# A change to a kernel

A Trainium2 kernel in raw Bass. Each change is traced through the code before it is run; then its result is given, and at the end why.

## The inputs

From the reference program:

~~~python
D_MODEL = 1024
BATCH = 1
SEQ = 256
DEPTH = 1
CHUNK = 64
EPS = 1e-6
NEG_BIG = -1e30
HG_HEADS = 8
HG_DK = 128
HG_DV = 128
HG_QK = HG_HEADS * HG_DK
HG_W = HG_HEADS * HG_DV
ML_HEADS = 4
ML_DQK = 128
ML_DV = 256
ML_CONV = 4
ML_QK = ML_HEADS * ML_DQK
ML_W = ML_HEADS * ML_DV
MB_HEADS = 16
MB_P = 64
MB_GROUPS = 4
MB_N = 128
MB_CONV = 4
MB_W = MB_HEADS * MB_P
MB_CONV_DIM = MB_W + 2 * MB_GROUPS * MB_N
D_FF = 2816
FFN_CONV = 3
N_BRANCH = 3
IN_SPLITS = (HG_QK, HG_QK, HG_W, HG_W,
             2 * ML_QK, ML_W, 2 * ML_HEADS, ML_W,
             MB_W, MB_CONV_DIM, MB_HEADS,
             N_BRANCH * D_MODEL)
N_IN = sum(IN_SPLITS)
DEPTH_2 = 2
GRID_W = 64
CTX_LEN = 256
A_WIDTH = D_MODEL // 4
A_GROUPS = 4
A_GDIM = A_WIDTH // A_GROUPS
CHUNK_2 = 128
B_HEAD_DIM = 64
B_HEADS = (D_MODEL // 2) // B_HEAD_DIM
B_KV_HEADS = B_HEADS // 4
B_WIDTH = B_HEADS * B_HEAD_DIM
WINDOW = 128
BLOCK = 128
C_V_DIM = 64
C_QK_DIM = C_V_DIM // 2
C_HEADS = (D_MODEL // 4) // C_V_DIM
def setup_inputs(seed=0):
    out = dict(first_inputs(seed))
    for name, value in second_inputs(seed + 1).items():
        if name != "x":
            out[name + "_2"] = value
    return out
def setup_inputs(seed=0):
    import zlib
    import numpy as np
    out = dict(_drawn_inputs(seed))
    spreads = {}
    factors = {'hg_norm_g': 3.815,
     'ml_conv_b': 8.0,
     'ml_norm_g': 4.073,
     'mb_conv_b': 4.33,
     'ffn_conv_b': 4.489,
     'b_ada_2': 4.096,
     'norm1_g_2': 8.0,
     'norm2_g_2': 8.0,
     'a_bs_2': 8.0,
     'b_qnorm_2': 8.0,
     'b_knorm_2': 8.0,
     'b_sink_2': 8.0,
     'c_qnorm_2': 8.0,
     'c_knorm_2': 8.0,
     'c_lam_2': 8.0,
     'c_subln_2': 64.0,
     'conv_b_2': 8.0}
    for name, (base, spread) in spreads.items():
        noise = np.random.default_rng([zlib.crc32(name.encode()), seed]).standard_normal(out[name].shape)
        drawn = base * np.exp(spread * noise) if base else spread * noise
        out[name] = jnp.asarray(drawn.astype(out[name].dtype))
    for name, factor in factors.items():
        out[name] = (out[name] * factor).astype(out[name].dtype)
    return out
~~~

## The kernel

This version passes the check below. Parts that the changes do not touch are left out, as marked.

~~~python
from contextlib import ExitStack, contextmanager
import numpy as np
import concourse.bass as bass
from concourse import mybir
F32 = mybir.dt.float32
F32R = mybir.dt.float32r
U8 = mybir.dt.uint8
ALU = mybir.AluOpType
ACT = mybir.ActivationFunctionType
AX = mybir.AxisListType
P = 128
D = 1024
DT = D // P
# ... lines 14 to 53 left out
class Core:
# ... lines 55 to 72 left out
    def phase(self):
        yield self.block
# ... lines 75 to 101 left out
    def split_low(self, eng, g, by):
        c = self.place(g)
        if c is None or self.stream[c][1] != by:
            return
        for i, piece in enumerate(self.pieces(c)):
            eng.wait_ge(self.high_ready.handle, 2 * g + i + 1)
            eng.tensor_tensor(self.low[:, g % 2, piece], self.ring[:, c % RING, piece],
                              self.high[:, g % 2, piece].bitcast(F32), ALU.subtract).then_inc(*self.low_ready[self.stream[c][1]].one())
# ... lines 110 to 148 left out
    for _ in range(n):
# ... lines 150 to 156 left out
        self.core, self.cond, self.select, self.bias, self.result, self.sums = core, cond, select, bias, result, sums
# ... lines 158 to 160 left out
        core, slot = self.core, self.core.ring[:, c % RING, :].rearrange("p (k n) -> p k n", k=DT)
# ... lines 162 to 184 left out
        core, g = self.core, n // self.TOGETHER
# ... lines 186 to 203 left out
        self.core, self.bias, self.result = core, bias, result
# ... lines 205 to 207 left out
        core, slot = self.core, self.core.ring[:, c % RING, :].rearrange("p (j k) -> p j k", j=2)
# ... lines 209 to 228 left out
    def __init__(self, core, name, X, H, streams, ident, bank, idle=None, between=(0, 0, 0)):
        self.core, self.X, self.H, self.streams, self.ident, self.bank = core, X, H, streams, ident, bank
# ... lines 231 to 239 left out
        self.before = {id(x): x.total for x in [self.squared, self.summed, self.rooted, self.turned, self.spread_out, self.folded]
                       + self.valued + self.highed + self.lowed}
# ... lines 242 to 258 left out
        core = self.core
# ... lines 260 to 272 left out
        core = self.core
# ... lines 274 to 285 left out
        core = self.core
# ... lines 287 to 292 left out
        core, per = self.core, self.n // len(biases)
# ... lines 294 to 302 left out
        core = self.core
# ... lines 304 to 427 left out
class AttentionAhead(Hook):
    def __init__(self, core, i, adaM, pv, rows=None):
        self.core, self.i, self.adaM, self.pv, self.rows = core, i, adaM, pv, rows
# ... lines 431 to 437 left out
    def dve(self, dve, link, n):
        core, nc, pv, lamc, scratch = self.core, self.core.nc, self.pv, self.core.lam, self.core.lam[:, 4:]
# ... lines 440 to 445 left out
        if n == (1 if self.i == 0 else 6):
            gains = core.mod_gains
# ... lines 448 to 453 left out
            if self.i == 0:
                fcol = pv("final", DT).rearrange("p a b -> p (a b)")
                link(nc.vector.tensor_tensor(core.first_weight, fcol, fcol, ALU.mult))
                link(nc.vector.tensor_scalar(core.first_weight, core.first_weight, EPS, None, ALU.add))
                link(nc.vector.tensor_tensor(core.first_gain, fcol, gains[:, 0, :, 0], ALU.mult))
# ... lines 459 to 464 left out
    def __init__(self, core, out, X, written):
        self.core, self.out, self.X, self.written, self.stored = core, out, X, written, core.sig("output_stored")
    def sp(self, sp, t):
        sp.wait_ge(*self.written.at(t + 1))
        sp.dma_start(self.out[t * P:(t + 1) * P, :], self.X[:, t, 0:S]).then_inc(*self.stored.dma())
class BranchNorm:
    def __init__(self, core, b, src, gain, gate, roots, per_root, Y):
        self.core, self.b, self.src, self.gain, self.gate, self.roots, self.per, self.Y = core, b, src, gain, gate, roots, per_root, Y
        self.root0 = (0, 4, 6)[b]
        self.squared, self.summed, self.rooted, self.valued, self.high, self.low = (core.sig("branch_" + n) for n in (
            "squared", "summed", "rooted", "valued", "high_ready", "low_ready"))
    def square(self, act, p):
        flat = self.src[:, 2 * p:2 * p + 2, :]
        out = self.core.norm_sq[:, p, :].rearrange("p (a b) -> p a b", a=2)
        self.core.nc.scalar.activation(out, flat, ACT.Square).then_inc(*self.squared.one())
    def sums(self, pe, p, bank):
        nc, psum, sq = self.core.nc, self.core.psum, self.core.norm_sq
        pe.wait_ge(*self.squared.at(4 * self.b + p + 1))
        if self.per == 1:
            mm = nc.tensor.matmul(psum[:, bank, :], self.core.ones[:, :], sq[:, p, :], start=True, stop=True)
        else:
            for i in range(2):
                mm = nc.tensor.matmul(psum[:, bank, p % 2 * S:(p % 2 + 1) * S], self.core.ones[:, :], sq[:, p, i * S:(i + 1) * S],
                                      start=(i == 0), stop=(i == 1), skip_group_check=True)
        mm.then_inc(*self.summed.one())
    def root(self, act, r, bank):
        act.wait_ge(*self.summed.at(4 * self.b + (r + 1) * self.per))
        self.core.nc.scalar.activation(self.roots[r], self.core.psum[:, bank, :], ACT.Sqrt, scale=1.0 / (P * self.per),
                                       bias=self.core.eps[:, 0:1]).then_inc(*self.rooted.one())
    def reciprocal(self, dve, link, r):
        dve.wait_ge(*self.rooted.at(self.root0 + r + 1))
        link(self.core.nc.vector.reciprocal(self.roots[r], self.roots[r]))
    def value(self, dve, link, p):
        nc, r = self.core.nc, p // self.per
        for i in range(2):
            t = 2 * p + i
            o = i * S if self.per == 1 else p % 2 * S
            ins = nc.vector.scalar_tensor_tensor(self.src[:, t, :], self.src[:, t, :], self.gain(t), self.roots[r][:, o:o + S],
                                                 ALU.mult, ALU.mult)
        if self.gate is not None:
            link(ins)
            pair = self.src[:, 2 * p:2 * p + 2, :]
            ins = nc.vector.tensor_tensor(pair, pair, self.gate[:, 2 * p:2 * p + 2, :], ALU.mult)
        ins.then_inc(*self.valued.one())
    def part_high(self, act, p):
        act.wait_ge(*self.valued.at(4 * self.b + p + 1))
        self.core.nc.scalar.activation(self.Y[0][:, 2 * p:2 * p + 2, :], self.src[:, 2 * p:2 * p + 2, :], ACT.Copy)\
            .then_inc(*self.high.one())
    def part_low(self, dve, p):
        dve.wait_ge(*self.high.at(4 * self.b + p + 1))
        self.core.nc.vector.tensor_tensor(self.Y[1][:, 2 * p:2 * p + 2, :], self.src[:, 2 * p:2 * p + 2, :],
                                          self.Y[0][:, 2 * p:2 * p + 2, :].bitcast(F32), ALU.subtract).then_inc(*self.low.one())
def pack_columns(items):
    at, n = {}, 0
    for name, w in items:
        at[name] = (n, w)
        n += w
    return at, n
PARS = [("norm1", DT), ("hg_norm", 1), ("ml_w", 4 * DT), ("ml_b", DT), ("ml_norm", 2), ("mb_w", 4 * 16),
        ("mb_b", 16), ("mb_norm", DT), ("norm2", DT), ("ff_w", 3 * 44), ("ff_b", 44), ("final", DT), ("mb_d", DT),
        ("gate_i", 1), ("gate_f", 1), ("dt_bias", 1), ("a_log", 1), ("cond", 2 * DT)]
for _i in range(LAYERS):
    PARS += [(f"{n}{_i}", w) for n, w in (
        ("norm1_", DT), ("norm2_", DT), ("b_ada", N_ADA), ("cw", 132), ("cb", 44), ("a_bs", 4),
        ("gain_b", 128), ("gain_c", 64), ("subln", 64), ("sink", 8), ("lam", 128))]
PAR_AT, PAR_N = pack_columns(PARS)
CONS = [("ident", P), ("causal", P), ("window", 2 * BANK), ("cos_b", 2 * 64), ("sin_b", 2 * 64),
        ("cos_c", 2 * 32), ("sin_c", 2 * 32)]
CON_AT, CON_N = pack_columns(CONS)
SMALL = [L for L in LEVELS if L <= 16]
LEV_N = (len(SMALL) + 1) * 32
def build(nc, a, out):
    with ExitStack() as ctx:
        core = Core(nc, ctx)
        sb, sig = core.sbuf, core.sig
# ... lines 540 to 559 stand in the diff
            return par[:, o:o + n]
        def pv(name, a_):
            o, w = PAR_AT[name]
            return par[:, o:o + w].rearrange("p (a b) -> p a b", a=a_)
        def cn(name, i=0, n=None):
            o, w = CON_AT[name]
            return con[:, o + i:o + i + (w if n is None else n)]
        def view(o, a_, b_):
            assert o + a_ * b_ <= HYBRID, (o, a_, b_)
            return core.arena[:, o:o + a_ * b_].rearrange("p (a b) -> p a b", a=a_)
        ident = cn("ident")
        causal = cn("causal")
        stream, counts = core.stream, [0, 0]
        NM = N_ADA * P // UNIT
        def modulation_slot():
            layer = 0 if counts[0] < NM else 1
            stream.append(((a["w_ada_2"], a["w_ada_rows"])[layer][counts[layer]], None))
            counts[layer] += 1
        def add(name, idx, low, first, rides=()):
            for i, n in enumerate(idx):
                stream.append((a[name][n], low if i else first))
                if i in rides:
                    modulation_slot()
        w_in_at = {"q": 0, "f": 4, "v": 8, "g": 12, "ml_qk": 16, "ml_v": 20, "ml_o": 24, "z": 28, "xbc": 32,
                   "gate0": 40, "gate1": 44, "gate2": 48}
        for n, (name, u) in enumerate(PLACES):
            src = a["w_in"][w_in_at[name] + u] if name in w_in_at else a["w_" + name][u]
            stream.append((src, "pool" if name in LOW_BY_POOL and n != 1 else "dve"))
            if n in RIDES:
                modulation_slot()
# ... lines 590 to 596 stand in the diff
                for half in range(2):
                    add("w_up_2", range(up0 + FFH * half, up0 + FFH * (half + 1)), "dve", "pool", ROW_RIDES[f"up{half}"])
                    add("w_down_2", range(down0 + half, down0 + 2 * DT, 2), "dve", "dve", ROW_RIDES[f"down{half}"])
            else:
                add("w_up_2", range(up0, up0 + FFT), "dve", "pool")
                add("w_down_2", range(down0, down0 + 2 * DT), "dve", "dve")
        assert counts == [NM, NM]
        with nc.Block() as core.block:
            x_ready = [sig(f"stream_ready_{half}") for half in range(2)]
            par_ready, const_set = sig("parameters_ready"), sig("constants_set")
            @core.block.sync
            def _(sp):
                for half in range(2):
                    sp.dma_start(X[:, 4 * half:4 * half + 4, 0:S], a["x"].rearrange("(k p) t -> p k t", p=P)[:, 4 * half:4 * half + 4, :])\
                        .then_inc(*x_ready[half].dma())
                o_, w_ = CON_AT["ident"]
                sp.dma_start(con[:, o_:o_ + w_], a["con"][:, o_:o_ + w_]).then_inc(*sig("identity_ready").dma())
                core.load(sp, 0)
                sp.dma_start(par[:, :], a["par"]).then_inc(*par_ready.dma())
            @core.block.vector
            def _(dve):
                nc.vector.memset(core.ones[:, :], 1.0)
                spread = [(1 - 0.8 + 0.6 * float(np.exp(-0.3 * i))) ** -2 for i in range(LAYERS)]
                for c, factor in enumerate([1.0, EPS, 64.0, 32.0] + spread):
                    nc.vector.memset(core.eps[:, c:c + 1], EPS * factor)
                nc.vector.memset(cond[:, :, :], 0.0).then_inc(*const_set.one())
            @contextmanager
            def arena(name):
                with nc.sbuf_tensor(name, [P, HYBRID], F32) as core.arena:
                    yield
                core.arena = None
            mod = Modulation(core, cond, select[:, :], pv("b_ada0", N_ADA), adaM[0][:, :, :], mod_sums)
            rows = RowModulation(core, pv("b_ada1", N_ADA), adaM[1])
            norm2 = TokenNorm(core, "second", X, H, [Stream(0, lambda t: pr("norm2", t), None, core.norm_sq)], ident, 3, 7, (3, 3, 6))
            with arena("arena_hybrid"):
                hybrid_block(core, a, X, H, pr, pv, cn, con, view, ident, causal, small, mod, norm2)
            def norms_of(i):
                gains, rt = core.mod_gains, core.norm_rt[:, :].rearrange("p (a b) -> p a b", a=4)
                shift = lambda s_: lambda t: adaM[i][:, t, s_:s_ + 1]
                ctx = Stream(1, lambda t: gains[:, 0, t, 1:2], shift(1), core.norm_sq)
                if i == 0:
                    own = Stream(0, lambda t: core.first_gain[:, t:t + 1], shift(0), rt, core.first_weight)
                    return (TokenNorm(core, "stream", X, H, [own, Stream(0, None, None, rt, own=False)], ident, 6),
                            TokenNorm(core, "context", X, H, [ctx], ident, 7))
                return TokenNorm(core, "stream", X, H, [ctx, Stream(0, lambda t: gains[:, 0, t, 0:1], shift(0), rt)], ident, 6, 7, (4, 3, 7)), None
            written = sig("proj_bank_free")
            xnorm, cnorm = norms_of(0)
            feed_forward(core, "1", X, H, S, norm2, lambda k, t: pr("ff_w", k * 44 + t), lambda t: pr("ff_b", t), 2,
                         lambda i, ps: nc.vector.tensor_tensor(X[:, i, 0:S], ps[:, 0:S], X[:, i, 0:S], ALU.add),
                         (4, 5, 6, 0, 1, 2, 7, 3), {}, sig("unit_done"), (2, 3, 4, 5, 0, 1),
                         [[NormBehind(xnorm, written, {4 * p + 3: p for p in range(4)}), ContextAhead(cnorm, core.eps[:, 0:1]),
                           AttentionAhead(core, 0, adaM[0], pv)]])
            for i in range(LAYERS):
                last = i == LAYERS - 1
                T = S if last else 2 * S
                def residual(part):
                    def f(n_, ps, only=None):
                        for s_ in only or range(T // S):
                            ins = nc.vector.scalar_tensor_tensor(X[:, n_, s_ * S:(s_ + 1) * S], ps[:, s_ * S:(s_ + 1) * S],
                                                                 adaM[i][:, part * DT + n_, s_:s_ + 1], X[:, n_, s_ * S:(s_ + 1) * S],
                                                                 ALU.mult, ALU.add)
                        return ins
                    return f
                side = None if last else rows
                with arena(f"arena_attention{i}"):
                    joined = attention_layer(core, a, i, X, H, pr, pv, cn, view, ident, small, adaM[i], xnorm,
                                             [written.at(n) for n in (-3, -2)])
                with ExitStack() as held:
                    gains, rt = core.mod_gains, core.norm_rt[:, :].rearrange("p (a b) -> p a b", a=4)
                    streams = [Stream(s_, lambda t, s_=s_: gains[:, 1, t, s_:s_ + 1], lambda t, s_=s_: adaM[i][:, 3 * DT + t, s_:s_ + 1],
                                      (core.norm_sq, rt)[s_]) for s_ in range(T // S)]
                    if last:
                        norm2 = TokenNorm(core, "second", X, H, streams, ident, 6, 7, (3, 3, 7))
                    else:
                        norm2 = TwoNorms(TokenNorm(core, "second", X, H, streams[:1], ident, 6),
# ... lines 672 to 687 left out
            @core.block.sync
            def _(sp):
                sp.wait_ge(store.stored.handle, 16 * DT)
def hybrid_block(core, a, X, H, pr, pv, cn, con, view, ident, causal, small, mod, norm2):
# ... lines 692 to 1084 left out
    with core.phase() as block:
        @block.sync
        def _(sp):
            for c in range(1, RING):
                core.load(sp, c)
            sp.dma_start(con[:, P:], a["con"][:, P:]).then_inc(*con_ready.dma())
            sp.dma_start(lv_in, a["levels"]).then_inc(*mk_ready.dma())
            sp.dma_start(flat(wg), a["w_gates"]).then_inc(*wg_ready.dma())
            core.release(sp, UNITS, mod)
            for half in range(2):
                sp.wait_ge(x_ready[half].handle, 16)
            sp.wait_ge(par_ready.handle, 16)
            sp.wait_ge(*ml.low.at(8))
            sp.dma_start(X[:, :, S:2 * S], a["ctx"].rearrange("(k p) t -> p k t", p=P)).then_inc(*sig("context_ready").dma())
            sp.wait_ge(core.sig("constants_ready").handle, 16)
        @block.tensor
# ... lines 1101 to 1182 left out
        @block.scalar
# ... lines 1184 to 1312 left out
        @block.gpsimd
        def _(pool):
            core.split_low(pool, 0, "pool")
            for n in range(1, UNITS):
                core.split_low(pool, n, "pool")
        @block.vector
        def _(dve):
            link = linker(dve, sig("dve_chain"))
            def low(n):
                core.split_low(dve, n, "dve")
# ... lines 1323 to 1445 left out
    core.taken = UNITS
def out_projection(core, a, H, T, operand, order, banks, first_use, residual, norm, eps, side):
    nc, units = core.nc, 4
    acc, free = core.sig("proj_acc_ready"), core.sig("proj_bank_free")
    g0 = core.taken
# ... lines 1451 to 1459 left out
    with core.phase() as block:
        @block.sync
        def _(sp):
            if side:
                for handle, value in first_use[0]:
                    sp.wait_ge(handle, value)
                sp.dma_start(side.rows[:, :, :].rearrange("p a b -> p (a b)"), a["cond_rows"]).then_inc(*side.rows_in.dma())
            core.release(sp, g0 + units, side)
        @block.tensor
        def _(pe):
            for n in range(whole):
                w = core.parts(g0 + n, DT, UNIT)
                for j in range(2):
                    i = 2 * n + j
                    if i >= len(banks):
                        pe.wait_ge(*free.at(i - len(banks) + 1))
                    else:
                        for handle, value in first_use.get(banks[i], ()):
                            pe.wait_ge(handle, value)
                    for at, k in enumerate(order if i == 0 else range(DT)):
                        if j == 0:
                            core.wait_parts(pe, g0 + n, k, DT)
                        if i == 0:
                            operand(pe, k)
                        mm = product(nc, core.psum[:, banks[i % len(banks)], 0:T], [p[:, k, j * P:(j + 1) * P] for p in w],
                                     [p[:, k, 0:T] for p in H], at == 0, at == DT - 1)
                    mm.then_inc(*acc.one())
                if n >= 1 and not split:
                    norm.sums(pe, n - 1)
            if not split:
                norm.sums(pe, units - 1)
                norm.spread(pe)
            else:
                n, w = whole, core.parts(g0 + whole, DT, UNIT)
                for s_ in range(2):
                    for j in range(2):
                        i = 2 * n + 2 * s_ + j
                        pe.wait_ge(*free.at(i - len(banks) + 1))
                        for k in range(DT):
                            if s_ == 0 and j == 0:
                                core.wait_parts(pe, g0 + n, k, DT)
                            if s_ and j and k == DT // 2:
                                norm.first.spread(pe)
                            mm = product(nc, bank(i)[:, s_ * S:(s_ + 1) * S], [p[:, k, j * P:(j + 1) * P] for p in w],
                                         [p[:, k, s_ * S:(s_ + 1) * S] for p in H], k == 0, k == DT - 1)
                        mm.then_inc(*acc.one())
                        if s_ and j == 0:
                            norm.first.sums(pe, units - 1)
        @block.scalar
        def _(act):
            for n in range(units):
                if n >= 1:
                    act.wait_ge(*acc.at(2 * n))
                core.split_high(act, g0 + n + 1)
                if side and n == 0:
                    act.wait_ge(side.rows_in.handle, 16)
                    core.nc.scalar.activation(side.rows[:, :, :], side.rows[:, :, :], ACT.Silu).then_inc(*side.rows_ready.one())
                if n >= 1:
                    act.wait_ge(*free.at(2 * n))
                    for each in norms:
                        each.square(act, n - 1)
            norms[0].root_table(act)
            act.wait_ge(*free.at(2 * units))
            norms[0].square(act, units - 1)
            norms[0].root(act, eps)
        @block.gpsimd
        def _(pool):
            for n in range(units):
                core.split_low(pool, g0 + n + 1, "pool")
        @block.vector
        def _(dve):
            for n in range(units):
                for each in norms:
                    each.fold(dve, n - 1)
                if n in rides:
                    side.dot(dve, m0 + rides.index(n), core.place(g0 + n) + 1)
                core.split_low(dve, g0 + n + 1, "dve")
                for i in (2 * n, 2 * n + 1):
                    dve.wait_ge(*acc.at(i + 1))
                    residual(i, bank(i), (0,) if n == whole else None).then_inc(*free.one())
            if split:
                dve.wait_ge(*acc.at(2 * units + 1))
                residual(2 * units - 2, bank(2 * units), (1,)).then_inc(*free.one())
            norms[0].reciprocal(dve)
# ... lines 1544 to 1547 left out
def feed_forward(core, tag, X, H, T, norm, cw, cb, lead, residual, up_banks, first_use, done_before, down_banks, hooks, side=None, rest=None):
# ... lines 1549 to 1573 left out
def up(core, H, T, first, n_units, lead_tap, conv3, tmp, uh, ul, norm, banks, first_use, done_before, side=None, rides=(), rest=None):
# ... lines 1575 to 1581 left out
    g0 = core.taken
# ... lines 1583 to 1586 left out
    with core.phase() as block:
        @block.sync
        def _(sp):
            core.release(sp, g0 + n_units, side)
        @block.tensor
        def _(pe):
            for n in range(n_units):
                w = core.parts(g0 + n, DT, UNIT)
                together = norm is not None and n == 0
                if together and split:
                    for j in range(2):
                        for handle, value in first_use.get(banks[j], ()):
                            pe.wait_ge(handle, value)
                    for s_, each in enumerate((norm.first, norm.later)):
                        cols = slice(s_ * S, (s_ + 1) * S)
                        for k in range(DT):
                            if s_ == 0:
                                core.wait_parts(pe, g0, k, DT)
                            each.operand(pe, k)
                            for j in range(2):
                                mm = product(nc, bank(j)[:, cols], [p[:, k, j * P:(j + 1) * P] for p in w],
                                             [p[:, k, cols] for p in H], k == 0, k == DT - 1)
                                if s_ and k == DT - 1:
                                    mm.then_inc(*acc.one())
                            if s_ == 0 and k == 4:
                                norm.later.sums(pe, DT // 2 - 1)
                            if s_ == 0 and k == 6:
                                norm.later.spread(pe)
                    continue
                for a_ in range(2 * DT):
                    k, j = (a_ // 2, a_ % 2) if together else (a_ % DT, a_ // DT)
                    i = 2 * n + j
                    if k == 0 and i >= len(banks):
                        pe.wait_ge(*free.at(i - len(banks) + 1))
                    elif k == 0:
                        for handle, value in first_use.get(banks[i], ()):
                            pe.wait_ge(handle, value)
                    if j == 0:
                        core.wait_parts(pe, g0 + n, k, DT)
                        if together:
                            norm.operand(pe, k)
                    mm = product(nc, bank(i)[:, 0:T], [p[:, k, j * P:(j + 1) * P] for p in w],
                                 [p[:, k, 0:T] for p in H], k == 0, k == DT - 1)
                    if k == DT - 1:
                        mm.then_inc(*acc.one())
        @block.vector
        def _(dve):
            link = linker(dve, core.sig("dve_chain"))
            def multiply(n):
                dve.wait_ge(*sil.at(n + 1))
                g = tmp[:, 2 * (n % 2), :]
                link(nc.vector.tensor_tensor(g, g, tmp[:, 2 * (n % 2) + 1, :], ALU.mult))
                dve.sem_inc(*prod.one())
            def convolve(n, j):
                i = 2 * n + j
                dve.wait_ge(*tap.at(i + 1))
                conv3(link, first + n + FFT * j, tmp[:, 2 * (n % 2) + j, :], bank(i))
                dve.sem_inc(*free.one())
                if j == 0:
                    dve.sem_inc(*filt.one())
            if norm and split:
                norm.parts(dve, rest[0])
            elif norm:
                norm.parts(dve)
            for n in range(n_units + 1):
                if n:
                    convolve(n - 1, 1)
                if n < n_units:
                    core.split_low(dve, g0 + n + 1, "dve")
                if n:
                    multiply(n - 1)
                if n in rides:
                    side.dot(dve, m0 + rides.index(n), core.place(g0 + n) + 1)
                if n < n_units:
                    convolve(n, 0)
        @block.scalar
        def _(act):
            def first_tap(n, j):
                i = 2 * n + j
                w, b = lead_tap(first + n + FFT * j)
                act.wait_ge(*acc.at(i + 1))
                if n >= 2 and j == 0:
                    act.wait_ge(*lo.at(n - 1))
                elif j == 0 and lo.base:
                    act.wait_ge(*lo.at(0))
                nc.scalar.activation(tmp[:, 2 * (n % 2) + j, :], bank(i)[:, 0:T], ACT.Identity, bias=b, scale=w)\
                    .then_inc(*tap.one())
            def first_weights():
                act.wait_ge(*done_before.at(0))
                core.split_high(act, g0 + 1)
            if norm and split:
                norm.highs(act, rest[1].at(1), first_weights)
            else:
                first_weights()
                if norm:
                    norm.highs(act)
            for n in range(n_units + 1):
                if n:
                    first_tap(n - 1, 1)
                if 0 < n < n_units:
                    core.split_high(act, g0 + n + 1)
                if n:
                    g = tmp[:, 2 * ((n - 1) % 2), :]
                    act.wait_ge(*filt.at(n))
                    nc.scalar.activation(g, g, ACT.Silu).then_inc(*sil.one())
                if n < n_units:
                    first_tap(n, 0)
                if n:
                    act.wait_ge(*prod.at(n))
                    nc.scalar.activation(uh[:, n - 1, :], tmp[:, 2 * ((n - 1) % 2), :], ACT.Copy).then_inc(*hi.one())
        @block.gpsimd
        def _(pool):
            for n in range(n_units):
                pool.wait_ge(*hi.at(n + 1))
                nc.gpsimd.tensor_tensor(ul[:, n, :], tmp[:, 2 * (n % 2), :], uh[:, n, :].bitcast(F32), ALU.subtract)\
                    .then_inc(*lo.one())
def down(core, u, T, both, banks, first_use, residual, hooks, side, rides):
# ... lines 1704 to 1708 left out
    g0 = core.taken
# ... lines 1710 to 1716 left out
    with core.phase() as block:
        @block.sync
        def _(sp):
            for n in range(units):
                core.release(sp, g0 + n + 1, side)
                for hook in hooks if n % per == per - 1 else ():
                    hook.sp(sp, n // per)
        @block.tensor
        def _(pe):
            for n in range(units):
                t, h = n // per, n % per
                w = core.parts(g0 + n, FFH, P)
                if h == 0 and t >= len(banks):
                    pe.wait_ge(*free.at(t - len(banks) + 1))
                elif h == 0:
                    for handle, value in first_use.get(banks[t], ()):
                        pe.wait_ge(handle, value)
                for k in range(FFH):
                    core.wait_parts(pe, g0 + n, k, FFH)
                    if t == 0:
                        pe.wait_ge(*lo.at(FFH * h + k + 1 - kept))
                    mm = product(nc, bank(t)[:, 0:T], [p[:, k, :] for p in w], [p[:, FFH * h + k, 0:T] for p in u],
                                 h == 0 and k == 0, h == per - 1 and k == FFH - 1)
                mm.then_inc(*(acc if h == per - 1 else past).one())
                for hook in hooks:
                    hook.pe(pe, n)
            for hook in hooks:
                hook.pe(pe, units)
        @block.scalar
        def _(act):
            for n in range(units):
                t, h = n // per, n % per
                if n and h:
                    act.wait_ge(*past.at(t + 1))
                elif n:
                    act.wait_ge(*acc.at(t))
                core.split_high(act, g0 + n + 1)
                for hook in hooks:
                    hook.act(act, n)
            for hook in hooks:
                hook.act(act, units)
        @block.gpsimd
        def _(pool):
            for n in range(units):
                core.split_low(pool, g0 + n + 1, "pool")
        @block.vector
        def _(dve):
            link = linker(dve, core.sig("dve_chain"))
            for n in range(units):
                t, h = n // per, n % per
                if n == 0:
                    core.split_low(dve, g0 + 1, "dve")
                if n in rides:
                    side.dot(dve, m0 + rides.index(n), core.place(g0 + n) + 1)
                if n:
                    core.split_low(dve, g0 + n + 1, "dve")
                if h == per - 1:
                    dve.wait_ge(*acc.at(t + 1))
                    residual(t, bank(t)).then_inc(*free.one())
                for hook in hooks:
                    hook.dve(dve, link, n)
def attention_layer(core, a, i, X, H, pr, pv, cn, view, ident, small, adaM, norm, banks_read):
# ... lines 1779 to 1783 left out
    ORDER = (6, 5, 7, 4, 2, 3, 1, 0)
# ... lines 1785 to 1789 left out
    LAST = [max(s for s, (u, _) in enumerate(HU) if u == w) for w in ORDER]
    FIRST = [min(s for s, (u, _) in enumerate(HU) if u == w) for w in ORDER]
    slot_c, slot_b, slot_a = LAST[1], LAST[5], LAST[6]
    S0 = slot_c + 3
    g0 = core.taken
    core.taken += len(ORDER)
# ... lines 1796 to 1812 left out
        at += a_ * b_
        return v_
    zq, zk, zcq, zck, zau, zav = (take(NT, w) for w in (512, 128, 256, 256, 256, 256))
    TT = take(9, 512)
    bv1 = take(NT, 2 * 65).rearrange("p t (h c) -> p t h c", h=2)
    cv = take(NT, 4 * 64)
    ws_t = take(1, 512)[:, 0]
    OB, OC = take(8, 65), take(4, 64)
    ETx = take(4, 512)
    ET = ETx.rearrange("p (u g) k -> p u g k", u=2)
    cols = take(1, 512)[:, 0]
    used = 0
    def columns_of(*shape):
        nonlocal used
        n = int(np.prod(shape))
        v_ = cols[:, used:used + n]
        used += n
        return v_ if len(shape) == 1 else v_.rearrange("p (a b) -> p a b", a=shape[0])
    ssq, ssk, sscq, ssck, ssav = (columns_of(NT, w) for w in (8, 2, 8, 8, 4))
    nrq, nrcq = columns_of(NT, 8), columns_of(NT, 8)
    mx, nb = columns_of(2 * U), columns_of(2 * U)
    tot, subs = columns_of(NT, 8), columns_of(NT, 4)
    csum, crec, cmix = columns_of(NT, 8), columns_of(NT, 8), columns_of(NT, 4)
    nsink = columns_of(8)
    E = core.norm_rt[:, :].rearrange("p (u g k) -> p u g k", u=2, g=2)
    r2 = core.norm_sq[:, :, :].rearrange("p a b -> p (a b)")
    tmp, sq = r2[:, 0:1024], r2[:, 1024:2048].rearrange("p (a b) -> p a b", a=2)
    lamc = core.lam
    wsT = ws_t.rearrange("p (g q) -> p g q", g=4)
    done, act_read, reduced = sig("half_unit_done"), sig("half_unit_read"), sig("squares_reduced")
    ws_in = sig("spatial_weights_ready")
    root_b, root_c, root_a = sig("roots_b"), sig("roots_c"), sig("roots_a")
    prep_b, prep_c, prep_a = sig("prepared_b"), sig("prepared_c"), sig("prepared_a")
    tu, tu_act, tu_dve = sig("turned"), sig("turned_read_by_act"), sig("turned_read_by_dve")
    scr, mxr, exr, tb, tbc, ov, ovr = (sig(n) for n in (
        "at_scores_ready", "at_max_ready", "at_exp_ready", "at_turned", "at_turned_read", "at_out_ready", "at_out_read"))
    snk, snk_exp = sig("sinks_added"), sig("sinks_exp")
    su, su_read = sig("side_written"), sig("side_read")
    b_done, c_done, sub_s = sig("b_normed"), sig("c_joined"), sig("subln_steps")
    ones_r, final_done, mixed = sig("ones_ready"), sig("final_norm_done"), sig("maps_mixed")
    SQUARED = (4, 2, 3, 6, 5, 1)
    def squares_before(s):
        return sum(1 for u, _ in HU[:s] if u in SQUARED)
    def long(u):
        return units[u][1] < 2
    def two_turns(u):
        return units[u][0] == "B" and long(u)
    def turns_before(u):
        return sum(2 if two_turns(x) else 1 for x in range(u) if units[x])
    def keys(u):
        return (0, 512) if long(u) else (S, S)
    SIDE = [("mix", 0), ("mix", 1)] + [("cat", j) for j in (0, 1, 6, 7, 2, 3, 4, 5)]
    def side_at(st):
        return range(6, len(SIDE)) if st == TAIL[-1] else [st - TAIL[0] - 3] if 3 <= st - TAIL[0] < 9 else []
    def side_bank(n):
        return n % 2 if n < 8 else n - 4
    def rope(dve, link, zz, n, w, t, kind, m):
        f = w // 4
        cosv = cn("cos_" + kind, t * w, w).unsqueeze(1).broadcast_to([P, n, w])
        sinv = cn("sin_" + kind, t * w, w).rearrange("p (x e f) -> p x e f", x=2, e=2)
        m1 = m[:, 0:n * w].rearrange("p (n w) -> p n w", n=n)
        m2 = m[:, n * w:2 * n * w].rearrange("p (n w) -> p n w", n=n)
        z5, m5 = (v_.rearrange("p n (x e f) -> p n x e f", x=2, e=2) for v_ in (zz, m2))
        nc.vector.tensor_tensor(m1, zz, cosv, ALU.mult)
        for e in range(2):
            ins = nc.vector.tensor_tensor(m5[:, :, :, e, :], z5[:, :, :, 1 - e, :],
                                          sinv[:, :, e, :].unsqueeze(1).broadcast_to([P, n, 2, f]), ALU.mult)
        link(ins)
        link(nc.vector.tensor_tensor(zz, m1, m2, ALU.add))
    def zq_heads(t, g):
        return zq[:, t, :].rearrange("p (j g c) -> p g j c", j=4, g=2)[:, g]
    with core.phase() as block:
        @block.sync
        def _(sp):
            sp.wait_ge(*sig("proj_acc_ready").at(0))
# ... lines 1888 to 1893 stand in the diff
                kind, t, h = units[u]
                k0, nk = keys(u)
                bank = 2 + 2 * (u % 2)
                if u >= 2:
                    pe.wait_ge(*exr.at(rank(u - 1)))
                if u in (0, 1):
                    pe.wait_ge(*tu_act.at(2))
                    pe.wait_ge(*tu_dve.at(2))
                if u in (B0, B0 + 1):
                    pe.wait_ge(*tu_act.at(4))
                    pe.wait_ge(*tu_dve.at(4))
                if u == B0 + 3:
                    pe.wait_ge(*tu_act.at(5))
                for m in range(2):
                    if kind == "B":
                        r, n, jq, jk = 64 * m, 64, h, 4
                    else:
                        r, n, jq, jk = 64 * (h % 2) + 32 * m, 32, 5 + h // 2, 7 + h // 2
                    mm = nc.tensor.matmul(psum[:, bank + m, 0:nk], TT[r:r + n, jq, t * P:(t + 1) * P],
                                          TT[r:r + n, jk, k0:k0 + nk], start=True, stop=True, tile_position=(r, 0))
                mm.then_inc(*scr.one())
            def turn(u, second):
                kind, t, h = units[u]
                nk = keys(u)[1]
                if second and not two_turns(u):
                    return
                use = turns_before(u) + second
                if kind == "C":
                    pe.wait_ge(*mixed.at(rank(u + 1)))
                elif not second:
                    pe.wait_ge(*exr.at(rank(u + 1)))
                if use:
                    pe.wait_ge(*tbc.at(use))
                if u == B0:
                    pe.wait_ge(*tu_act.at(5))
                for m in (0,) if kind == "C" else (second,) if long(u) else (0, 1):
                    for kt in range(nk // P):
                        c = kt * P if long(u) else m * S + kt * P
                        mm = nc.tensor.transpose(psum[:, 6, c:c + P], E[:, u % 2, m, kt * P:(kt + 1) * P], ident)
                mm.then_inc(*tb.one())
            def values(u):
                kind, t, h = units[u]
                k0, nk = keys(u)
                pe.wait_ge(*tbc.at(turns_before(u + 1)))
                if rank(u):
                    pe.wait_ge(*ovr.at(rank(u)))
                if u == B0:
                    pe.wait_ge(*ones_r.at(1))
                for m in range(2 if kind == "B" else 1):
                    for kt in range(nk // P):
                        if kind == "B":
                            o_, v_ = psum[:, 7, 65 * m:65 * m + 65], bv1[:, k0 // P + kt, m, :]
                        else:
                            o_, v_ = psum[:, 7, 0:64], cv[:, k0 // P + kt, 64 * h:64 * h + 64]
                        mm = column_groups(nc, o_, ET[:, u % 2, m, kt * P:(kt + 1) * P], v_, kt == 0, kt == nk // P - 1)
                mm.then_inc(*ov.one())
            def first_part(st):
                if real(st - 2):
                    turn(st - 2, 0)
                if real(st):
                    scores(st)
            def second_part(st):
                if real(st - 2):
                    turn(st - 2, 1)
                if real(st - 3):
                    values(st - 3)
            def turn_c():
                pe.wait_ge(*prep_c.at(1))
                if not last:
                    pe.wait_ge(*final_done.at(1))
                for j in range(4):
                    src = (zcq if j < 2 else zck)[:, :, j % 2 * P:(j % 2 + 1) * P]
                    for t in range(NQ if j < 2 else NT):
                        mm = nc.tensor.transpose(psum[:, 2 + j, t * P:(t + 1) * P], src[:, t, :], ident)
# ... lines 1968 to 2026 left out
            for s in range(NS):
                w_, half = HU[s]
                g = ORDER.index(w_)
                w = core.parts(g0 + g, DT, UNIT)
# ... lines 2031 to 2037 left out
                for a_ in range(2 * DT):
                    k, e = (a_ // 2, a_ % 2) if by_part else (a_ % DT, a_ // DT)
                    t = 2 * half + e
                    if s == FIRST[g] and e == 0:
                        core.wait_parts(pe, g0 + g, k, DT)
# ... lines 2043 to 2060 left out
        @block.scalar
        def _(act):
# ... lines 2063 to 2091 left out
            def high(g):
                if g >= 2:
                    act.wait_ge(*done.at(LAST[g - 2] + 1))
                core.split_high(act, g0 + g)
# ... lines 2096 to 2155 left out
            for s in range(NS + 1):
# ... lines 2157 to 2168 left out
                for g in range(2, len(ORDER) + 1):
# ... lines 2170 to 2194 left out
        @block.vector
        def _(dve):
# ... lines 2197 to 2353 left out
            if last:
                parts(0)
                core.split_low(dve, g0 + 1, "dve")
                parts(1)
            else:
                core.split_low(dve, g0 + 1, "dve")
# ... lines 2360 to 2363 left out
            for s in range(NS + 1):
# ... lines 2365 to 2378 left out
                for g in range(2, len(ORDER) + 1):
                    if LAST[g - 2] + 1 == s:
                        core.split_low(dve, g0 + g, "dve")
# ... lines 2382 to 2453 left out
def lay_out(i):
# ... lines 2455 to 2483 left out
    return {
# ... lines 2485 to 2491 left out
        "cond_rows": np.broadcast_to(np.concatenate([np.asarray(i["c_2"])[0], np.asarray(i["c_ctx_2"])])[None], (P, 2 * D)), "w_in_2": units_of(i["w_in_2"]),
# ... lines 2493 to 2507 left out
~~~

## The check

Each version is built for the chip and then run in the instruction-level simulator with its race detector on. The run must end, and the outputs must be finite and agree with the reference within bounds. A version can fail by a data race, a semaphore race, a deadlock, NaN or inf, wrong values, a read of memory that it has not written, or a refusal by the build. The simulator fills memory that was never written with NaN and refuses most reads of bytes that still belong to an earlier tile. The race detector takes semaphore waits and drains, with what follows from them, as order. Queue order serves between TensorE's matmuls and transposes, except in the row-tile case below; on another engine it does not order a compute instruction's write after an earlier compute instruction's read, whatever the distance. It also counts as data races, when nothing orders them, two engines on one PSUM bank and 32-partition quadrant, reads included; two matmuls from different row tiles of one tiling mode into one bank and quadrant; and two Pool instructions in which different Q7 cores both read or both write the same 16 partitions, the cores being counted from each operand's start partition. A wait on an engine's compute instruction covers its earlier compute instructions. Most reads of SBUF or PSUM bytes last written under another tensor's name are refused, padding included.

## Change 1, to the kernel above

~~~diff
--- before.py
+++ after.py
@@ -540,20 +540,20 @@
         par = sb("par", [P, PAR_N])
         con = sb("con", [P, CON_N])
         X = sb("X", [P, DT, 2 * S])
-        core.first_gain, core.first_weight = (sb(n, [P, DT])[:, :] for n in ("first_gain", "first_weight"))
-        core.mod_gains = sb("mod_gains", [P, 2, DT, 2])
         H = tuple(sb(n, [P, DT, 2 * S], F32R) for n in ("h_high", "h_low"))
         core.ones = sb("ones", [P, P])
         core.eps = sb("eps", [P, 4 + LAYERS])
         core.norm_sq = sb("norm_sq", [P, 4, 512])
         core.norm_rt = sb("norm_rt", [P, 2048])
         core.norm_tokens = sb("norm_tokens", [P, 8])
+        core.first_gain, core.first_weight = (sb(n, [P, DT])[:, :] for n in ("first_gain", "first_weight"))
         adaM = [sb(f"modulation{i}", [P, N_ADA, 2]) for i in range(LAYERS)]
         cond = sb("cond", [P, DT, 30 + Modulation.ROWS])
         mod_sums = core.mod_sums = sb("mod_sums", [P, 2, UNIT])
         select = sb("select", [P, Modulation.ROWS])
         small = sb("small", [P, 64])
         core.gate_columns = sb("gate_columns", [P, ST, 3, MB_H])
+        core.mod_gains = sb("mod_gains", [P, 2, DT, 2])
         core.lam = sb("lam", [P, 4 + 64])
         def pr(name, i=0, n=1):
             o = PAR_AT[name][0] + i
@@ -590,7 +590,8 @@
         add("w_up", range(FFT), "dve", "dve")
         add("w_down", range(2 * DT), "dve", "dve")
         for i in range(LAYERS):
-            add("w_in_2", [8 * i + n for n in (6, 5, 7, 4, 2, 3, 1, 0)], "dve", "pool")
+            add("w_in_2", [8 * i + n for n in (6, 5)], "dve", "pool")
+            add("w_in_2", [8 * i + n for n in (7, 4, 2, 3, 1, 0)], "pool", "pool")
             add("w_out_2", range(4 * i, 4 * i + 4), "pool" if i else "dve", "dve", ROW_RIDES["out"] if i == 0 else ())
             up0, down0 = FFT * i, 2 * DT * i
             if i < LAYERS - 1:
@@ -1888,6 +1889,10 @@
             sp.dma_start(ws_t, a["a_ws"][i]).then_inc(*ws_in.dma())
             core.release(sp, g0 + len(ORDER))
             sp.wait_ge(*ws_in.at(16))
+        @block.gpsimd
+        def _(pool):
+            for g in range(2, len(ORDER)):
+                core.split_low(pool, g0 + g, "pool")
         @block.tensor
         def _(pe):
             def scores(u):
~~~

### Trace

1. Hunks in order.
 - Allocation: `first_gain`, `first_weight` move below `norm_tokens`; `mod_gains` moves below `gate_columns`. Shapes and names stay.
 - Stream: per layer, `w_in_2` places 2..7 get owner "pool" instead of "dve"; places 0 and 1 are added by their own `add`.
 - `attention_layer`: a new Pool body calls `split_low(pool, g0 + g, "pool")` for g = 2..7. It touches `low`, `high`, `ring`, `high_ready`, `low_ready["pool"]`.

2. Does anything use the moved buffers before they exist? The lines passed over create `norm_sq`, `adaM`, `cond`, `mod_sums`, `select`, `small` and others; none reads `mod_gains` or `first_gain`. The readers (`norms_of`, `AttentionAhead.dve`, the second norm's `streams` in `build`) come later. The sizes are unchanged, all F32, so the total is the same and addresses stay 4-byte multiples. Each buffer keeps its name, so ownership of its bytes does not change hands.

3. Owners. `stream.append((a[name][n], low if i else first))`: here `i` is the position in the list. First add: place 0 (unit 6) gets "pool", place 1 (unit 5) gets "dve". Before, place 0 was "pool" and place 1 "dve" as well. Second add: low and first are both "pool", so places 2..7 (units 7,4,2,3,1,0) are all "pool". `rides` is empty, so stream order and length stay the same, and `assert counts == [NM, NM]` is untouched.

4. Is each place split exactly once? Place 0: `down` before either attention layer has Pool run `split_low(pool, g0 + n + 1, "pool")`, whose last trip is the next phase's first unit. Place 1: DVE calls `core.split_low(dve, g0 + 1, "dve")` in both branches of `if last`. Places 2..7: the new body runs `range(2, 8)`; DVE's loop for these returns at `self.stream[c][1] != by`. Place 8, the first `w_out_2` unit, has first = "dve", and DVE's `range(2, len(ORDER)+1)` still reaches g = 8. None missed, none doubled.

5. Can Pool overwrite `low` while PE reads it? Take g = 2, slot (g0+2)%2, last used by place 0. Pool waits `high_ready` ≥ 2(g0+2)+1. ACT gives that increment only in `high(g)`, after `act.wait_ge(*done.at(LAST[g - 2] + 1))`, so PE has finished every half-unit with place 0's weight. For g = 5 the wait is on LAST[3]+1, for g = 7 on LAST[5]+1. The write follows PE's reads by ACT's chain, with no reliance on Pool queue order.

6. Change of writer on a slot. Place 2 is written by Pool over place 0, also Pool's, already consumed by PE. Place 3 covers DVE's place 1: PE waited on DVE's low and `done` followed. Place 8 is DVE over Pool's place 6: DVE waits `high_ready` of place 8, which follows PE's completion of place 6, which follows Pool's increment. Each WAW is ordered.

7. Can ACT overwrite `high` while Pool still reads it? ACT's write for g+2 waits for PE's `done` on g, and PE reaches that only with `wait_parts` satisfied for g, low part included. `wait_parts` and `release` bodies are left out; other units, such as the `w_out_2` of layer 1 and `PLACES` in `LOW_BY_POOL`, already go by Pool through the same calls, keyed by the stream's owner field.

8. Deadlock? Pool waits only on `high_ready`; ACT's high for g waits on `done` of g-2, never on low of g. PE for g needs low g, which needs high g. The chain descends in g. Earlier Pool bodies end before this one in program order: `down`'s last split awaits place 0's high, given by ACT in `down` itself. The next body begins at g0+8+1 in `out_projection`, after place 7. No cycle.

9. Operands. Pool subtracts F32 ring and bitcast `high` into `low`, SBUF only, as Pool already does elsewhere; no PSUM is involved. All operands cover the same partitions, so each Q7 core stays on its own 16.

10. Waits lost. DVE no longer waits on `high_ready` for places 2..7, and PE's waits on those places no longer cover earlier DVE work. A PSUM bank or scratch reuse leaning on this would become a race. Printed hand-offs have named semaphores (`act_read`, `tu_act`, `tu_dve`, `tbc`, `ovr`), and H parts are needed first by place 0. The half-unit bank lines and DVE body are left out.

11. Weighing: the riskiest new access is Pool's write to `low[:, g % 2]`, closed by `done.at(LAST[g - 2] + 1)` ahead of `split_high`. The remaining exposure is an implicit order in step 10, a possible race rather than a shown one. The forecast is a pass.

Verdict before the run: it passes the check (chance of passing: 81 in 100).

### Result

The version passed the check. It also gave the right result on a Trainium2 chip.

## Why change 1 passed

A near version deadlocked:

~~~text
DeadlockException: Deadlock detected!
simulate(): machine quiescent with 46 timeline(s) still parked — deadlock:
  core 0 I-11603: parked on SemWait { wait: SyncWait { sync_type: semaphore, id: 224, ant_name: Some("half_unit_done"), wait_mode: sem_ge_imm, wait_value: Some(2), wait_reg: None }, receive_overhead_ns: 8 }
  core 0 I-12009: parked on SemWait { wait: SyncWait { sync_type: semaphore, id: 225, ant_name: Some("half_unit_read"), wait_mode: sem_ge_imm, wait_value: Some(2), wait_reg: None }, receive_overhead_ns: 7 }
[cut]
~~~

From that version to this one:

~~~diff
--- before.py
+++ after.py
@@ -591,5 +591,6 @@
         add("w_down", range(2 * DT), "dve", "dve")
         for i in range(LAYERS):
-            add("w_in_2", [8 * i + n for n in (6, 5, 7, 4, 2, 3, 1, 0)], "pool", "pool")
+            add("w_in_2", [8 * i + n for n in (6, 5)], "dve", "pool")
+            add("w_in_2", [8 * i + n for n in (7, 4, 2, 3, 1, 0)], "pool", "pool")
             add("w_out_2", range(4 * i, 4 * i + 4), "pool" if i else "dve", "dve", ROW_RIDES["out"] if i == 0 else ())
             up0, down0 = FFT * i, 2 * DT * i
@@ -1889,4 +1890,8 @@
             core.release(sp, g0 + len(ORDER))
             sp.wait_ge(*ws_in.at(16))
+        @block.gpsimd
+        def _(pool):
+            for g in range(2, len(ORDER)):
+                core.split_low(pool, g0 + g, "pool")
         @block.tensor
         def _(pe):
~~~

The easiest break is ownership without a caller. `split_low` returns when `self.stream[c][1] != by`, so a place marked "pool" is split only if some Pool body calls `split_low` for it.

Here places 2 to 7 are marked "pool", and the new body `for g in range(2, len(ORDER))` calls each one once. Place 0 is split by the phase before, through calls such as `core.split_low(pool, g0 + n + 1, "pool")`. Place 1 stays "dve" and is split by `core.split_low(dve, g0 + 1, "dve")`.

The near version marked all eight places with `"pool", "pool"` and had no Pool body in `attention_layer`. Place 1 then had no splitter: the DVE call returned at once. Its run parked on `half_unit_done` at 2 and `half_unit_read` at 2. That fits PE, likely, finishing at most one half-unit (the wait for 2 is still parked) and then waiting in `core.wait_parts` for a low part that never comes; the cut message does not show that wait.

Overwriting is held by `act.wait_ge(*done.at(LAST[g - 2] + 1))` before `core.split_high(act, g0 + g)`. Pool waits on `high_ready` from that split, so PE has done with the unit of the same `g % 2` slot before Pool writes. This rule comes from the code.

The trace in hindsight. The forecast was right. Step 4 decided it, by counting one splitter for each place; step 5 closed the overwrite of `low`, and step 8 the cycle.

Step 10's "DVE no longer waits on `high_ready` for places 2..7, and PE's waits on those places no longer cover earlier DVE work" was left as an open doubt; the simulator result settles it for the checker, and the chip run gave the right values.

Steps 7 and 10 rested on left-out lines: the `wait_parts` and `release` bodies, the half-unit bank lines and the DVE body. No step's count is wrong.

To carry over. When the owner tag of a streamed weight unit changes, match every tagged place with exactly one `split_low` call by that engine, in the phase that runs it or, for its first unit, in the phase before, and check that the slot's last reader is waited for before the new writer starts.
